# Windowed pooling mix, layer norm and top-4 mixture-of-experts with final norm

A Trainium2 kernel in raw Bass, and a series of changes to it. Each change is traced through the code, then its result is given.

The kernel mixes windowed differences of the input, normalises the result into `x1_t`, stores it to `x1_rows` and, scaled by `ALPHA`, to `sum_rows`, and routes each token to four of 32 experts. A dynamic loop over `jobs` then runs on the engines: sync streams weights and biases, scalar and vector or gpsimd split operands into high and low parts, the tensor engine multiplies, and gpsimd gathers token rows and accumulates results into `sum_rows`. A last phase loads `sum_rows` into `fin`, normalises it with `ln2` and stores `out`. Explicit semaphores order the engines and the DMAs. The buffers made by `place` share one SBUF region, which holds the mixing data first, then the rings `w_hi` and `w_lo`, then `fin` and `gb2`.

## The inputs

The reference program's inputs, by name, type and shape:

~~~text
x: float32 [1, 1024, 1024]
pool_w: float32 [1, 4, 256, 256]
pool_scale: float32 [1, 1024]
sc_w_in: float32 [0, 1024, 3072]
sc_conv_w: float32 [0, 3, 1024]
sc_w_out: float32 [0, 1024, 1024]
cf_w_in: float32 [0, 1024, 2048]
cf_b_in: float32 [0, 2048]
cf_dw_w: float32 [0, 31, 1024]
cf_dw_b: float32 [0, 1024]
cf_ln_g: float32 [0, 1024]
cf_ln_b: float32 [0, 1024]
cf_w_out: float32 [0, 1024, 1024]
cf_b_out: float32 [0, 1024]
mix_ln_g: float32 [1, 1024]
mix_ln_b: float32 [1, 1024]
router_w: float32 [1, 1024, 32]
router_b: float32 [1, 32]
moe_w_gu: float32 [1, 32, 1024, 2048]
moe_b_gu: float32 [1, 32, 2048]
moe_w_dn: float32 [1, 32, 1024, 1024]
moe_b_dn: float32 [1, 32, 1024]
ffn_ln_g: float32 [1, 1024]
ffn_ln_b: float32 [1, 1024]
~~~

## The kernel

This version passes the check below. Parts that the changes do not touch are left out, as marked.

~~~python
import concourse.bass as bass
from concourse import mybir
from contextlib import ExitStack
F32 = mybir.dt.float32
F32R = mybir.dt.float32r
BF16 = mybir.dt.bfloat16
I32 = mybir.dt.int32
ALU = mybir.AluOpType
ACT = mybir.ActivationFunctionType
AX = mybir.AxisListType
P = 128
D = 1024
SEQ = 1024
KD = D // P
NT = SEQ // P
GROUPS = 4
WINDOWS = (2, 4, 8, 16)
REACH = 16
HALO = (NT - 1) * REACH
EXPERTS = 32
TOPK = 4
SLOTS = 154
TAIL = SLOTS - P
QUARTERS = 4
QW = D // QUARTERS
QP = QUARTERS * TAIL
MORE = -(-SEQ // SLOTS) - 1
OVER = TOPK * SEQ // SLOTS
JOBS = EXPERTS + OVER + 2
WIDTHS = (SLOTS, 140, P)
LISTS = MORE + 3
CANDIDATES = LISTS * EXPERTS
TABLE = 64
T_ENDS = TABLE - 3
ALPHA = 2.0 ** 0.25
EPS = 1e-5
LIMIT = 7.0
SWIGLU = 1.702
FAR = 4096.0
GU = 8
DN = 4
UNITS = GU + DN
COLS = 256
LOADS = UNITS // 2
RAWS = 3
RING = 4
TILES = 2 * UNITS
HI_AHEAD, LO_AHEAD = 4, 3
POOL_LO = (3, 5)
POOL_STEPS = 11
K_IDENT, K_IOTA, K_TAKE, K_SCALE, K_OWN, K_BOFF = (
    0, P, 2 * P + QP, 2 * P + QP + 2, 2 * P + QP + 4, 2 * P + QP + 6)
K_END = K_BOFF + MORE + 2
C_BAND, C_FIRST, C_TRI = 0, GROUPS * P, 2 * GROUPS * P
C_SEG = C_TRI + P
C_LEVEL = C_SEG + NT * EXPERTS
C_UNDER = C_LEVEL + CANDIDATES
C_ECODE = C_UNDER + CANDIDATES
C_BCODE = C_ECODE + CANDIDATES
C_PIDX = C_BCODE + CANDIDATES
C_TOK = C_PIDX + 1
C_END = C_TOK + 3 * NT
def pool_n(job, n):
    return job * POOL_STEPS + n
def lo_count(pool, job, unit):
    own = [u for u in range(UNITS) if (u in POOL_LO) == pool]
    return job * len(own) + len([u for u in own if u <= unit])
def build_program(nc, x, w_mix, mix_scale, ln1, ln2, router_w, router_b, w_gu, w_dn, biases, keep, consts,
                  halo, out):
    x1_rows = nc.dram_tensor("x1_rows", [SEQ + SLOTS, D], F32).ap()
    sum_rows = nc.dram_tensor("sum_rows", [SEQ + SLOTS, D], F32).ap()
    x1_quarters, sum_quarters = (t.rearrange("r (q n) -> (r q) n", n=QW) for t in (x1_rows, sum_rows))
    ctx = ExitStack()
    with ctx:
        def sb(name, shape, dt=F32):
            return ctx.enter_context(nc.sbuf_tensor(name, shape, dt))
        def sem(name):
            return ctx.enter_context(nc.semaphore(name))
# ... lines 79 to 82 left out
        x_rows = sb("x_rows", [P, 2, D])
        x_parts = sb("x_parts", [P, KD, 2, SLOTS], F32R)
        act = sb("act", [P, KD, SLOTS])
        act_parts = sb("act_parts", [P, KD, 2, SLOTS], F32R)
        half = sb("half", [P, 2, 2, SLOTS])
        inner = sb("inner", [P, 2, 2, SLOTS])
        sig = sb("sig", [P, 2, SLOTS])
        up_gate = sb("up_gate", [P, 2, SLOTS])
        y_cols = sb("y_cols", [P, 2, 2, P])
        y_tail = sb("y_tail", [P, 2, DN, TAIL])
        y_rows = sb("y_rows", [P, 2, D])
        onehot = sb("onehot", [P, NT, P + QP], BF16)
# ... lines 95 to 110 left out
        x1_t = sb("x1_t", [P, 2, D])
        gb1 = sb("gb1", [P, 2, D])
        rw = sb("rw", [P, KD, EXPERTS])
        rb = sb("rb", [EXPERTS, 1])
# ... lines 115 to 117 left out
        halo_diff = x_rows[:, 0, 0:KD * HALO].rearrange("p (k n) -> p k n", n=HALO)
        mv = sb("mv", [P, 3, 18])
        sum_t = y_rows
        def place(name, shape, dt, offset):
            size = 4
            for n in shape[1:]:
                size *= n
            assert offset + size <= region
            return nc.alloc_sbuf_tensor_at(name, shape, dt, offset=region_at + offset)
        w_hi = place("w_hi", [P, RING, KD, 2, P], F32R, 0)
        w_lo = place("w_lo", [P, RING, KD, 2, P], F32R, region // 2)
        kb = 1024
        x_t = place("x_t", [P, NT, D], F32, 0)
        wm = place("wm", [P, KD, 2 * P], F32, 32 * kb)
        diffs = [place("diff", [P, KD, P], F32, 40 * kb), act[:, :, 0:P]]
        res = place("res", [P, 2, D], F32, 44 * kb)
        x1_cols = place("x1_cols", [P, KD, P], F32, 52 * kb)
        scale_b = place("scale_b", [P, D], F32, 56 * kb)
        fin = place("fin", [P, NT, D], F32, 0)
        gb2 = place("gb2", [P, 2, D], F32, 32 * kb)
        big, eq, cs, sel, ex = (place(n, [P, NT, EXPERTS], F32, (56 + i) * kb)
                                    for i, n in enumerate(("big", "eq", "cs", "sel", "ex")))
        lgt = place("lgt", [EXPERTS, P], F32, 62 * kb)
        top = sb("top", [P, NT, 8])
        per = sb("per", [P, 4, NT])
        in_four = sb("in_four", [P, NT, TOPK])
        mask = sb("mask", [P, NT, EXPERTS], BF16)
        cnt = sb("cnt", [P, EXPERTS])
        is_job, nth, term = (place(n, [P, LISTS, EXPERTS], F32, (48 + 2 * i) * kb)
                             for i, n in enumerate(("is_job", "nth", "term")))
        code = sb("code", [P, 2])
        ends = sb("ends", [P, 3])
        pair = [ctx.enter_context(nc.psum_tensor(f"pair{i}", [P, 2, 512], F32)) for i in range(4)]
        bank = [p[:, i] for p in pair for i in range(2)]
        unit_banks, ub, tb, dispatch_bank, rank_bank = pair[0:2], bank[0:4], bank[4:6], bank[6], bank[7]
        tail_bank = rank_bank
        s_band, s_kc, s_wm, s_gb, s_rw = sem("s_band"), sem("s_kc"), sem("s_wm"), sem("s_gb"), sem("s_rw")
        s_halo_in = sem("s_halo_in")
# ... lines 156 to 161 left out
        s_res = sem("s_res")
        s_dve = sem("s_dve")
        s_var = sem("s_var")
        s_std = sem("s_std")
        s_nrm = sem("s_nrm")
        s_xn = sem("s_xn")
        s_gx = sem("s_gx")
# ... lines 169 to 192 left out
        s_in = sem("s_in")
        s_ug = sem("s_ug")
        s_sig = sem("s_sig")
        s_act = sem("s_act")
        s_ahi, s_alo = sem("s_ahi"), sem("s_alo")
        s_ytr = sem("s_ytr")
        s_yrow = sem("s_yrow")
        s_col = sem("s_col")
        s_hot = sem("s_hot")
        s_disp = sem("s_disp")
        s_val = sem("s_val")
        s_pool = sem("s_pool")
        s_gat = [sem("s_gat_main"), sem("s_gat_tail")]
        s_xtr = sem("s_xtr")
        s_xhi, s_xlo = sem("s_xhi"), sem("s_xlo")
        s_bias, s_bcur = sem("s_bias"), sem("s_bcur")
        s_sum = [sem("s_sum_main"), sem("s_sum_tail")]
        s_fin = [sem(f"s_fin{i}") for i in range(NT)]
        s_gb2, s_out = sem("s_gb2"), sem("s_out")
        block = ctx.enter_context(nc.Block())
        def wait(eng, s, value):
            if not isinstance(value, int) or value > 0:
                eng.wait_ge(s, value)
        def apart(eng):
            eng.sem_inc(s_apart, 1)
        def of(job, unit):
            return (job + 1, unit - UNITS) if unit >= UNITS else (job, unit)
        def tile_n(j, u, t):
            return j * TILES + 2 * u + t + 1
        def out_of(j, u):
            return j * UNITS + 2 + u + 1
        def added(j):
            return j * 16 + 32
        def y_turned(j, i):
            return j * 4 + i + 2
        def rows_out(j):
            return j * 3 + 2
        def x_piece(part, piece):
            if piece == 0:
                return x_parts[:, :, part, P:SLOTS].rearrange("p (q h) s -> p h q s", h=2)
            return x_parts[:, 4 * piece - 4:4 * piece, part, 0:P]
        def turned(piece):
            if piece == 0:
                return tail_bank[:, 0:2 * QP].rearrange("p (h q s) -> p h q s", h=2, q=QUARTERS)
            return tb[piece - 1].rearrange("p (k s) -> p k s", k=4)
        def wait_raw(eng, job, unit):
            load = unit // 2
            eng.wait_ge(s_raw[load % RAWS], (job * (LOADS // RAWS) + load // RAWS + 1) * 16)
        def wait_lo(eng, job, unit):
            pool = unit in POOL_LO
            eng.wait_ge(s_lo[pool], lo_count(pool, job, unit))
        def unit_of_raw(t, unit):
            v = t[:, unit // 2 % RAWS, :, unit % 2 * COLS:(unit % 2 + 1) * COLS]
            if unit < GU:
                return v.rearrange("p k (n t) -> p k t n", t=2)
            return v.rearrange("p k (t n) -> p k t n", t=2)
        def lo_part(eng, job, unit):
            eng.wait_ge(s_hi, job * UNITS + unit + 1)
            r = unit % RING
            eng.tensor_tensor(w_lo[:, r], unit_of_raw(raw, unit), w_hi[:, r].bitcast(F32), ALU.subtract)\
               .then_inc(s_lo[unit in POOL_LO], 1)
        @block.sync
        def _(sp):
            def load_weights(e, load):
                slot = load % RAWS
                if load < GU // 2:
                    src = w_gu[e, :, load * 2 * COLS:(load + 1) * 2 * COLS]
                else:
                    src = w_dn[e, :, (load - GU // 2) * 2 * COLS:(load - GU // 2 + 1) * 2 * COLS]
                sp.dma_start(raw[:, slot], src.rearrange("(k p) n -> p k n", p=P)).then_inc(s_raw[slot], 16)
            sp.dma_start(x_t[:, 0], x[0:P, :]).then_inc(s_x[0], 16)
            sp.dma_start(cc[:, 0:C_TRI], consts[:, 0:C_TRI]).then_inc(s_band, 16)
            sp.dma_start(wm[:, :, :], w_mix.rearrange("(k p) n -> p k n", p=P)).then_inc(s_wm, 16)
            sp.dma_start(scale_b[:, :], mix_scale.to_broadcast((P, D))).then_inc(s_wm, 16)
            sp.dma_start(halo_band, halo.rearrange("p (g n) -> p g n", n=HALO)).then_inc(s_halo_in, 16)
            for i in range(NT - 1):
                sp.dma_start(halo_x[i * REACH:(i + 1) * REACH, :], x[(i + 1) * P - REACH:(i + 1) * P, :])\
                  .then_inc(s_halo_in, 16)
            sp.dma_start(x_t[:, 1], x[P:2 * P, :]).then_inc(s_x[1], 16)
            sp.dma_start(kc[:, :], keep).then_inc(s_kc, 16)
            sp.dma_start(x_t[:, 2], x[2 * P:3 * P, :]).then_inc(s_x[2], 16)
            sp.dma_start(cc[:, C_TRI:C_END], consts[:, C_TRI:C_END]).then_inc(s_kc, 16)
            for i in range(2):
                sp.dma_start(gb1[:, i], ln1[i:i + 1, :].to_broadcast((P, D))).then_inc(s_gb, 16)
            sp.dma_start(rw[:, :, :], router_w.rearrange("(k p) n -> p k n", p=P)).then_inc(s_rw, 16)
            sp.dma_start(rb[:, :], router_b.rearrange("o e -> e o")).then_inc(s_rw, 16)
            for i in range(3, NT):
                sp.dma_start(x_t[:, i], x[i * P:(i + 1) * P, :]).then_inc(s_x[i], 16)
            sp.wait_ge(s_zero, 1)
            zeros = x_rows[:, 1]
            sp.dma_start(x1_rows[SEQ:SEQ + P, :], zeros).then_inc(s_gb2, 16)
            sp.dma_start(x1_rows[SEQ + P:SEQ + SLOTS, :], zeros[0:TAIL]).then_inc(s_gb2, 16)
            load_weights(0, 0)
            sp.dma_start(bias_next[:, :], biases[0]).then_inc(s_bias, 16)
            for i in range(NT):
                sp.wait_ge(s_x1, i + 1)
                sp.dma_start(x1_rows[i * P:(i + 1) * P, :], x1_t[:, i % 2]).then_inc(s_st[i % 2], 16)
                sp.wait_ge(s_ax, i + 1)
                sp.dma_start(sum_rows[i * P:(i + 1) * P, :], sum_t[:, i % 2]).then_inc(s_st[i % 2], 16)
                if i in (1, 3):
                    load_weights(0, i // 2 + 1)
            sp.wait_ge(s_tab, 2)
            jobs = sp.value_load(table[0:1, 0, TABLE - 1:TABLE], min_val=EXPERTS, max_val=JOBS)
            with sp.Fori(0, jobs) as j:
                for q in range(LOADS):
                    if q % RAWS == 0:
                        nxt = q // RAWS
                        e = sp.value_load(table[0:1, 0, bass.ds(j + nxt, 1)], min_val=0, max_val=EXPERTS - 1)
                    for unit in (2 * q, 2 * q + 1):
                        wait_lo(sp, j, unit)
                        apart(sp)
                    load_weights(e, (q + RAWS) % LOADS)
                    if q == RAWS:
                        sp.wait_ge(s_bcur, j * 3 + 3)
                        apart(sp)
                        sp.dma_start(bias_next[:, :], biases[e]).then_inc(s_bias, 16)
            for s in s_sum:
                sp.wait_ge(s, added(jobs))
                apart(sp)
            sp.wait_ge(s_hi, jobs * UNITS + HI_AHEAD)
            apart(sp)
            sp.wait_ge(s_lo[0], lo_count(False, jobs, LO_AHEAD - 1))
            apart(sp)
            sp.wait_ge(s_tile, jobs * TILES)
            apart(sp)
            for i in range(NT):
                sp.dma_start(fin[:, i], sum_rows[i * P:(i + 1) * P, :]).then_inc(s_fin[i], 16)
                if i < 2:
                    sp.dma_start(gb2[:, i], ln2[i:i + 1, :].to_broadcast((P, D))).then_inc(s_gb2, 16)
            for i in range(NT):
                sp.wait_ge(s_x1, NT + i + 1)
                sp.dma_start(out[i * P:(i + 1) * P, :], fin[:, i]).then_inc(s_out, 16)
            sp.wait_ge(s_out, 16 * NT)
            for i in range(RAWS):
                sp.wait_ge(s_raw[i], jobs * (LOADS // RAWS) * 16 + 16)
            apart(sp)
            sp.wait_ge(s_bias, jobs * 16 + 16)
            apart(sp)
        @block.tensor
        def _(pe):
            def windows(i):
                pe.wait_ge(s_x[i], 16)
                for half in range(2):
                    if i > 0:
                        pe.wait_ge(s_diffc, 2 * i - 1 + half)
                    for c in range(4 * half, 4 * half + 4):
                        b = (C_FIRST if i == 0 else C_BAND) + c // 2 * P
# ... lines 340 to 347 left out
            def halo_windows():
                pe.wait_ge(s_halo_in, NT * 16)
                for c in range(KD):
                    last = pe.matmul(tb[c // 4][:, c % 4 * HALO:(c % 4 + 1) * HALO], halo_x[:, c * P:(c + 1) * P],
                                     halo_band[:, c // 2], start=True, stop=True)
                last.then_inc(s_halo, 1)
            def mix(i):
                for half in range(2):
                    pe.wait_ge(s_diffc, 2 * i + half + 1)
                    if i > 0:
                        pe.wait_ge(s_res, 2 * i - 1 + half)
                    for g in (2 * half, 2 * half + 1):
                        for k in range(2):
                            last = pe.matmul(ub[2 + half][:, g % 2 * 256:(g % 2 + 1) * 256],
                                             diffs[i % 2][:, 2 * g + k], wm[:, 2 * g + k], start=k == 0, stop=k == 1)
                    last.then_inc(s_h, 1)
            def turn_x1(i):
                pe.wait_ge(s_x1, i + 1)
                for half in range(2):
                    if i > 0:
                        pe.wait_ge(s_trc[half], i)
                    for c in range(4):
                        k = 4 * half + c
                        last = pe.transpose(tb[half][:, c * P:(c + 1) * P], x1_t[:, i % 2, k * P:(k + 1) * P], ident)
                    last.then_inc(s_tr, 1)
            def logits(i):
                if i > 0:
                    pe.wait_ge(s_lgc, i)
                for k in range(KD):
                    if k % 4 == 0:
                        pe.wait_ge(s_trc[k // 4], i + 1)
                    last = pe.matmul(rank_bank[0:EXPERTS, 0:P], rw[:, k], x1_cols[:, k],
                                     start=k == 0, stop=k == KD - 1)
                last.then_inc(s_lg, 1)
            def turn_logits(i):
                pe.wait_ge(s_lgc, i + 1)
                pe.transpose(dispatch_bank[:, i * EXPERTS:(i + 1) * EXPERTS], lgt[:, :], ident[0:EXPERTS, 0:EXPERTS])\
                  .then_inc(s_back, 1)
# ... lines 386 to 418 left out
            def dispatch(job):
                pe.wait_ge(s_hot, job + 1)
                wait(pe, s_val, job)
                for part, m in ((0, P), (1, QP)):
                    for i in range(NT):
                        last = pe.matmul(dispatch_bank[0:m, 8 * part:8 * part + 6], onehot[:, i, part * P:part * P + m],
                                         slot_src[:, i], start=i == 0, stop=i == NT - 1)
                last.then_inc(s_disp, 1)
# ... lines 427 to 492 left out
            def run_job(j, width):
                for u in range(UNITS):
                    products(j, u, width)
                    if u == 0:
                        turn_y(j - 1, DN - 1)
                    if u == 2:
                        dispatch(j + 1)
                    if u == GU - 1:
                        turn_x(j + 1)
                    if u > GU:
                        turn_y(j, u - GU - 1)
# ... lines 504 to 511 left out
        def _(ac):
            def hi_part(job, unit):
                wait_raw(ac, job, unit)
                ac.activation(w_hi[:, unit % RING], unit_of_raw(raw, unit), ACT.Copy).then_inc(s_hi, 1)
            def copy_diff(i):
                for half in range(2):
                    ac.wait_ge(s_diff, 2 * i + half + 1)
                    if i > 1:
                        ac.wait_ge(s_h, 2 * i - 3 + half)
                    ac.activation(diffs[i % 2][:, 4 * half:4 * half + 4], ub[half].rearrange("p (a b) -> p a b", b=P),
                                  ACT.Copy).then_inc(s_diffc, 1)
            def normalise(n, src):
                ac.wait_ge(s_var, n + 1)
                m = mv[:, n % 3]
                ac.activation(m[:, 15:16], m[:, 14:15], ACT.Sqrt).then_inc(s_std, 1)
                ac.wait_ge(s_nrm, n + 1)
                ac.activation(src, src, ACT.Identity, scale=m[:, 16:17], bias=m[:, 17:18]).then_inc(s_xn, 1)
            def store_sum(i):
                ac.wait_ge(s_x1, i + 1)
                if i >= 2:
                    ac.wait_ge(s_st[i % 2], i // 2 * 32)
                ac.activation(sum_t[:, i % 2], x1_t[:, i % 2], ACT.Copy, scale=ALPHA).then_inc(s_ax, 1)
            def copy_x1(i):
                ac.wait_ge(s_tr, 2 * i + 1)
                if i > 0:
                    ac.wait_ge(s_lg, i)
                ac.activation(x1_cols[:, 0:4].rearrange("p a b -> p (a b)"), tb[0], ACT.Copy)\
                  .then_inc(s_trc[0], 1)
            def copy_logits(i):
                ac.wait_ge(s_lg, i + 1)
                if i > 0:
                    ac.wait_ge(s_back, i)
                else:
                    ac.wait_ge(s_rw, 32)
                ac.activation(lgt[:, :], rank_bank[0:EXPERTS, 0:P], ACT.Identity, bias=rb[:, :]).then_inc(s_lgc, 1)
# ... lines 547 to 564 left out
            def copy_x(job):
                for piece in range(3):
                    ac.wait_ge(s_xtr, job * 3 + piece + 1)
                    ac.activation(x_piece(0, piece), turned(piece), ACT.Copy).then_inc(s_xhi, 1)
# ... lines 569 to 586 left out
                def split_act(u):
                    ac.wait_ge(s_act, j * GU + u + 1)
                    ac.activation(act_parts[:, u, 0], act[:, u], ACT.Copy).then_inc(s_ahi, 1)
                def second_half(u, t):
                    ac.wait_ge(s_tile, tile_n(j, u, t))
                    b = t * KD + u if u < GU else 2 * KD + 2 * (u - GU) + t
                    ac.activation(half[:, u % 2, t], ub[u % 2 * 2 + t][:, SLOTS:2 * SLOTS],
                                  ACT.Identity, bias=bias_cur[:, b:b + 1]).then_inc(s_half, 1)
                def gate_sigmoid(u):
                    ac.wait_ge(s_in, j * 2 * GU + 2 * u + 1)
                    ac.activation(sig[:, u % 2], inner[:, u % 2, 0], ACT.Sigmoid, scale=SWIGLU).then_inc(s_sig, 1)
# ... lines 598 to 620 left out
        def _(ve):
            done = [0]
            def then_wait(ins):
                done[0] += 1
                ins.then_inc(s_dve, 1)
                ve.wait_ge(s_dve, done[0])
            def norm_stats(n, halves):
                m = mv[:, n % 3]
                for half in range(2):
                    last = ve.bn_stats(m[:, 6 * half:6 * half + 6], halves[half])
                then_wait(last)
                then_wait(ve.bn_aggr(m[:, 12:14], m[:, 0:12]))
                ve.tensor_scalar(m[:, 14:15], m[:, 13:14], EPS, None, ALU.add).then_inc(s_var, 1)
            def norm_scale(n):
                m = mv[:, n % 3]
                ve.wait_ge(s_std, n + 1)
                then_wait(ve.reciprocal(m[:, 16:17], m[:, 15:16]))
                ve.tensor_scalar(m[:, 17:18], m[:, 12:13], m[:, 16:17], -1.0, ALU.mult, ALU.mult).then_inc(s_nrm, 1)
            ve.memset(x_rows[:, 1], 0.0).then_inc(s_zero, 1)
            ve.memset(y_cols[:, 1], 0.0).then_inc(s_zero, 1)
            ve.memset(y_tail[:, :, :, :], 0.0).then_inc(s_zero, 1)
            ve.wait_ge(s_wm, 32)
            ve.tensor_tensor(wm[:, :, :].rearrange("p (g k) n -> p g k n", k=2),
                             wm[:, :, :].rearrange("p (g k) n -> p g k n", k=2),
                             scale_b[:, :].rearrange("p (g o n) -> p g o n", g=GROUPS, o=1)
                             .to_broadcast((P, GROUPS, 2, 256)), ALU.mult).then_inc(s_scaled, 1)
            ve.wait_ge(s_halo, 1)
            for h in range(2):
# ... lines 649 to 651 left out
            def fixed_parts():
                ve.wait_ge(s_kc, 32)
                ve.tensor_copy(tri[:, 0], cc[:, C_TRI:C_TRI + P]).then_inc(s_zero, 1)
                ve.memset(tri[:, 1], 1.0).then_inc(s_zero, 1)
                ve.tensor_copy(slot_src[:, :, 0:3],
                               cc[:, C_TOK:C_TOK + 3 * NT].rearrange("p (i c) -> p i c", c=3)).then_inc(s_zero, 1)
            def residual(i):
# ... lines 659 to 661 left out
                for half in range(2):
                    ve.wait_ge(s_h, 2 * i + half + 1)
                    cols = slice(half * 512, half * 512 + 512)
                    ve.scalar_tensor_tensor(res[:, i % 2, cols], x_t[:, i, cols], ALPHA, ub[2 + half],
                                            ALU.mult, ALU.add).then_inc(s_res, 1)
                ve.wait_ge(s_res, 2 * i + 2)
                norm_stats(i, [res[:, i % 2, 0:512], res[:, i % 2, 512:1024]])
            def times_g(i):
                ve.wait_ge(s_xn, i + 1)
                if i >= 2:
                    ve.wait_ge(s_st[i % 2], i // 2 * 32)
                    ve.wait_ge(s_tr, 2 * i - 2)
                    ve.wait_ge(s_ax, i - 1)
                ve.tensor_tensor(x1_t[:, i % 2], res[:, i % 2], gb1[:, 0], ALU.mult).then_inc(s_gx, 1)
            def copy_x1(i):
                ve.wait_ge(s_tr, 2 * i + 2)
                if i > 0:
                    ve.wait_ge(s_lg, i)
                ve.tensor_copy(x1_cols[:, 4:8].rearrange("p a b -> p (a b)"), tb[1]).then_inc(s_trc[1], 1)
# ... lines 681 to 702 left out
            ve.tensor_tensor(eq[:, :, :], logits, fourth.to_broadcast(whole), ALU.is_equal)
            then_wait(ve.tensor_tensor(in_four[:, :, :], top[:, :, 0:TOPK], fourth.to_broadcast((P, NT, TOPK)),
                                       ALU.is_equal))
            ve.tensor_tensor(ex[:, :, :], logits, top[:, :, 0:1].to_broadcast(whole), ALU.subtract).then_inc(s_ex, 1)
            line = lambda t: t[:, :, :].rearrange("p i e -> p (i e)")
            ve.tensor_reduce(per[:, 1], in_four[:, :, :], AX.X, ALU.add)
            then_wait(ve.tensor_tensor_scan(line(cs), cc[:, C_SEG:C_SEG + NT * EXPERTS], line(eq), 0.0, ALU.mult, ALU.add))
            ve.tensor_tensor(big[:, :, :], logits, fourth.to_broadcast(whole), ALU.is_gt)
            then_wait(ve.tensor_tensor(cs[:, :, :], cs[:, :, :],
                                       per[:, 1].rearrange("p (i o) -> p i o", o=1).to_broadcast(whole), ALU.is_le))
            then_wait(ve.tensor_tensor(cs[:, :, :], cs[:, :, :], eq[:, :, :], ALU.mult))
            ve.tensor_tensor(mask[:, :, :], cs[:, :, :], big[:, :, :], ALU.add).then_inc(s_mask, 1)
            ve.wait_ge(s_mask, 1)
            ve.wait_ge(s_ex, 2)
            ve.tensor_tensor(ex[:, :, :], ex[:, :, :], mask[:, :, :], ALU.mult)
            then_wait(ve.tensor_scalar(sel[:, :, :], mask[:, :, :], -FAR, FAR, ALU.mult, ALU.add))
            then_wait(ve.tensor_reduce(per[:, 2], ex[:, :, :], AX.X, ALU.add))
            then_wait(ve.reciprocal(per[:, 3], per[:, 2]))
            then_wait(ve.tensor_tensor(ex[:, :, :], ex[:, :, :],
                                       per[:, 3].rearrange("p (i o) -> p i o", o=1).to_broadcast(whole), ALU.mult))
# ... lines 723 to 732 left out
            def hot(job):
                ve.wait_ge(s_col, job + 1)
                if not (isinstance(job, int) and job == 0):
                    ve.wait_ge(s_disp, job)
                shape = (P, NT, P + QP)
                ve.tensor_tensor(onehot[:, :, :],
                                 rank_col[:, :].rearrange("p (i o) -> p i o", o=1).to_broadcast(shape),
                                 kc[:, K_IOTA:K_IOTA + P + QP].rearrange("p (o s) -> p o s", o=1).to_broadcast(shape),
                                 ALU.is_equal).then_inc(s_hot, 1)
            def slot_values(job):
                ve.wait_ge(s_disp, job + 1)
                if not (isinstance(job, int) and job == 0):
                    ve.wait_ge(s_pool, pool_n(job - 1, 9))
                ve.tensor_copy(slot_val[:, :, :],
                               dispatch_bank[:, 0:16].rearrange("p (c n) -> p c n", n=8)[:, :, 0:6]).then_inc(s_val, 1)
            def x_lo_part(job):
                for piece in range(3):
                    ve.wait_ge(s_xhi, job * 3 + piece + 1)
                    ve.tensor_tensor(x_piece(1, piece), turned(piece), x_piece(0, piece).bitcast(F32), ALU.subtract)\
                      .then_inc(s_xlo, 1)
# ... lines 753 to 756 left out
            of_consts = lambda c: cc[:, c:c + CANDIDATES].rearrange("p (l e) -> p l e", e=EXPERTS)
            tokens = cnt[:, :].rearrange("p (o e) -> p o e", o=1).to_broadcast(lists)
            ve.tensor_tensor(is_job[:, :, :], tokens, of_consts(C_LEVEL), ALU.is_gt)
            then_wait(ve.tensor_tensor(term[:, :, :], tokens, of_consts(C_UNDER), ALU.is_gt))
            then_wait(ve.tensor_tensor(is_job[:, :, :], is_job[:, :, :], term[:, :, :], ALU.subtract))
            then_wait(ve.memset(flat(term), 1.0))
            slot_values(0)
            then_wait(ve.tensor_tensor_scan(flat(nth), flat(term), flat(is_job), 0.0, ALU.mult, ALU.add))
            for n, last_list in enumerate((MORE, MORE + 1, MORE + 2)):
                at = (last_list + 1) * EXPERTS
                last = ve.tensor_copy(ends[:, n:n + 1], flat(nth)[:, at - 1:at])
            then_wait(last)
            then_wait(ve.tensor_scalar(flat(nth), flat(nth), cc[:, C_PIDX:C_PIDX + 1], None, ALU.is_equal))
            then_wait(ve.tensor_tensor(flat(is_job), flat(is_job), flat(nth), ALU.mult))
            for n, c in ((0, C_ECODE), (1, C_BCODE)):
                then_wait(ve.tensor_tensor(flat(term), flat(is_job), cc[:, c:c + CANDIDATES], ALU.mult))
                then_wait(ve.tensor_reduce(code[:, n:n + 1], flat(term), AX.X, ALU.add))
            ve.tensor_scalar(code[:, 1:2], code[:, 1:2], float(MORE + 1), None, ALU.add).then_inc(s_code, 1)
            for n in (1, 2):
                then_wait(ve.tensor_scalar(per[:, 0, 0:1], ends[:, n - 1:n], 1.0, None, ALU.add))
                then_wait(ve.tensor_tensor(ends[:, n:n + 1], ends[:, n:n + 1], per[:, 0, 0:1], ALU.max))
            ve.wait_ge(s_row, 1)
# ... lines 779 to 785 left out
            with ve.Fori(0, jobs) as j:
                def lo_next(u):
                    job, unit = of(j, u + LO_AHEAD)
                    if unit not in POOL_LO:
                        lo_part(ve, job, unit)
                def whole(u, *to):
                    ve.wait_ge(s_half, tile_n(j, u, 1))
                    at = 0
                    for t in to:
                        cols = slice(at, at + t.shape[-1])
                        last = ve.tensor_tensor(t, unit_banks[u % 2][:, :, cols], half[:, u % 2, :, cols], ALU.add)
                        at += t.shape[-1]
                    last.then_inc(s_out_of, 1)
                ve.wait_ge(s_bias, j * 16 + 16)
                ve.tensor_copy(bias_cur[:, 0:KD], bias_next[:, 0:KD]).then_inc(s_bcur, 1)
                ve.tensor_copy(bias_cur[:, 2 * KD:3 * KD], bias_next[:, 2 * KD:3 * KD]).then_inc(s_bcur, 1)
                ve.tensor_scalar(bias_cur[:, KD:2 * KD], bias_next[:, KD:2 * KD], 1.0, None, ALU.add).then_inc(s_bcur, 1)
                for u in range(UNITS):
                    if u == 3:
# ... lines 805 to 807 left out
                    if u < GU:
                        g, v = inner[:, u % 2, 0], inner[:, u % 2, 1]
                        whole(u, inner[:, u % 2])
                        ve.wait_ge(s_out_of, out_of(j, u))
                        ve.tensor_scalar(g, g, LIMIT, None, ALU.min).then_inc(s_in, 1)
                        ve.tensor_scalar(v, v, 1.0 + LIMIT, 1.0 - LIMIT, ALU.min, ALU.max).then_inc(s_in, 1)
                        ve.wait_ge(s_in, j * 2 * GU + 2 * u + 2)
                        ve.tensor_tensor(up_gate[:, u % 2], v, g, ALU.mult).then_inc(s_ug, 1)
                        if u < GU - 1:
                            lo_next(u)
                        if u == 0:
                            hot(j + 1)
                        ve.wait_ge(s_sig, j * GU + u + 1)
                        ve.wait_ge(s_ug, j * GU + u + 1)
                        ve.tensor_tensor(act[:, u], up_gate[:, u % 2], sig[:, u % 2], ALU.mult).then_inc(s_act, 1)
                    else:
                        i = u - GU
                        ve.wait_ge(s_ytr, y_turned(j, i - 2) if i >= 2 else y_turned(j - 1, DN - 1))
                        whole(u, y_cols[:, i % 2], y_tail[:, :, i])
                    if u >= GU - 1:
                        lo_next(u)
            ve.wait_ge(s_gb2, 64)
            for i in range(NT + 2):
                if i < NT:
                    ve.wait_ge(s_fin[i], 16)
                    norm_stats(NT + i, [fin[:, i, 0:512], fin[:, i, 512:1024]])
                if 0 < i <= NT:
                    norm_scale(NT + i - 1)
                if i > 1:
                    ve.wait_ge(s_xn, NT + i - 1)
                    ve.tensor_tensor(fin[:, i - 2], fin[:, i - 2], gb2[:, 0], ALU.mult).then_inc(s_gx, 1)
        @block.gpsimd
        def _(po):
            po.wait_ge(s_zero, 1)
            for part, m in ((0, P), (1, TAIL)):
                po.dma_start(sum_rows[SEQ + part * P:SEQ + part * P + m, :], x_rows[0:m, 1]).then_inc(s_sum[part], 16)
            po.wait_ge(s_gb, 32)
            for i in range(NT):
                po.wait_ge(s_gx, i + 1)
                po.tensor_tensor(x1_t[:, i % 2], x1_t[:, i % 2], gb1[:, 1], ALU.add).then_inc(s_x1, 1)
            po.wait_ge(s_kc, 32)
            po.wait_ge(s_zero, 6)
            def columns(job, e, b):
                if not (isinstance(job, int) and job == 0):
                    po.wait_ge(s_disp, job)
                    apart(po)
                po.tensor_copy(slot_src[:, :, 3:6], gate3[:, :, bass.ds(e, 1), :].rearrange("p i o n -> p i (o n)"))\
                  .then_inc(s_pool, 1)
                po.wait_ge(s_pool, pool_n(job, 1))
                po.tensor_tensor(rank_col[:, :].rearrange("p (i o) -> p i o", o=1), rank[:, :, bass.ds(e, 1)],
                                 kc[:, bass.ds(K_BOFF + b, 1)].rearrange("p (a o) -> p a o", o=1).to_broadcast((P, NT, 1)),
                                 ALU.subtract).then_inc(s_col, 1)
            def rows(job):
                n = [1]
                def count(*instructions):
                    for ins in instructions:
                        n[0] += 1
                        ins.then_inc(s_pool, 1)
                    po.wait_ge(s_pool, pool_n(job, n[0]))
                    apart(po)
                if not isinstance(job, int):
                    for s in s_sum:
                        po.wait_ge(s, added(job - 1))
                    apart(po)
                count(po.tensor_copy(idx_cur[:, :], idx_next[:, :]),
                      po.tensor_copy(gate_cur[:, :], gate_next[:, :]))
                po.wait_ge(s_val, job + 1)
                v = lambda c: slot_val[:, :, c:c + 1].rearrange("p c o -> p (c o)")
                k = lambda c: kc[:, c:c + 2]
                count(po.tensor_tensor(tiny[:, 0], v(2), k(K_TAKE), ALU.mult),
                      po.tensor_tensor(tiny[:, 1], v(0), v(1), ALU.add),
                      po.tensor_tensor(tiny[:, 2], v(3), v(4), ALU.add))
                count(po.tensor_tensor(tiny[:, 0], k(K_OWN), tiny[:, 0], ALU.subtract),
                      po.tensor_tensor(tiny[:, 1], tiny[:, 1], k(K_SCALE), ALU.mult),
                      po.tensor_tensor(gate_next[:, :], tiny[:, 2], v(5), ALU.add))
                count(po.tensor_tensor(tiny[:, 1], tiny[:, 0], tiny[:, 1], ALU.add))
                count(po.tensor_copy(idx_next[:, :], tiny[:, 1]))
                assert n[0] == POOL_STEPS
                wait(po, s_xtr, job * 3)
                apart(po)
                for part, src, m, n in ((0, x1_rows, P, D), (1, x1_quarters, QP, QW)):
                    po.indirect_dma_start(out=x_rows[0:m, part, 0:n], out_offset=None, in_=src[:, :],
                                          in_offset=bass.IndirectOffsetOnAxis(ap=idx_next[0:m, part:part + 1], axis=0))\
                      .then_inc(s_gat[part], 16)
            def add_rows(j):
                po.wait_ge(s_yrow, rows_out(j))
                for part in range(2):
                    po.wait_ge(s_sum[part], j * 16 + 16)
                apart(po)
                for part, to, m, n in ((0, sum_rows, P, D), (1, sum_quarters, QP, QW)):
                    po.indirect_dma_start(out=to[:, :],
                                          out_offset=bass.IndirectOffsetOnAxis(ap=idx_cur[0:m, part:part + 1], axis=0),
                                          in_=y_rows[0:m, part, 0:n], in_offset=None, compute_op=ALU.add)\
                      .then_inc(s_sum[part], 16)
            po.tensor_copy(idx_next[:, :], kc[:, K_OWN:K_OWN + 2]).then_inc(s_init, 1)
            po.memset(gate_next[:, :], 0.0).then_inc(s_init, 1)
            po.wait_ge(s_init, 2)
            po.wait_ge(s_route, 1)
            columns(0, 0, 0)
            for s in s_st:
                po.wait_ge(s, NT // 2 * 32)
            for s in s_sum:
                po.wait_ge(s, 16)
            po.wait_ge(s_gb2, 32)
            rows(0)
            po.wait_ge(s_tab, 2)
            jobs = po.value_load(table[0:1, 0, TABLE - 1:TABLE], min_val=EXPERTS, max_val=JOBS)
            with po.Fori(0, jobs) as j:
                e = po.value_load(table[0:1, 0, bass.ds(j + 1, 1)], min_val=0, max_val=EXPERTS - 1)
                b = po.value_load(table[0:1, 1, bass.ds(j + 1, 1)], min_val=0, max_val=MORE + 1)
                columns(j + 1, e, b)
                def act_lo(u):
                    po.wait_ge(s_ahi, j * GU + u + 1)
                    po.tensor_tensor(act_parts[:, u, 1], act[:, u], act_parts[:, u, 0].bitcast(F32), ALU.subtract)\
                      .then_inc(s_alo, 1)
                for u in range(UNITS):
                    job, unit = of(j, u + LO_AHEAD)
                    if u == 4:
                        rows(j + 1)
                    if u == GU:
                        act_lo(u - 1)
                    if unit in POOL_LO:
                        lo_part(po, job, unit)
                    if 0 < u < GU:
                        act_lo(u - 1)
                    if u == 1:
                        add_rows(j)
            add_rows(jobs)
            po.wait_ge(s_gb2, 64)
            for i in range(NT):
                po.wait_ge(s_gx, NT + i + 1)
                po.tensor_tensor(fin[:, i], fin[:, i], gb2[:, 1], ALU.add).then_inc(s_x1, 1)
def constants():
    import numpy as np
    f = np.float32
    t = np.arange(P)
    row, col = t[:, None], t[None, :]
    parts = []
    for first in (False, True):
        for w in WINDOWS:
            n = np.minimum(col + 1, w) if first else np.full((1, P), w)
            parts.append(((row <= col) & (row > col - w)) / n - (row == col))
    parts.append(row < col)
    parts.append(np.tile((np.arange(NT * EXPERTS) % EXPERTS != 0)[None], (P, 1)))
    lists, e = np.divmod(np.arange(CANDIDATES), EXPERTS)
    level = np.select([lists == 0, lists <= MORE, lists == MORE + 1], [WIDTHS[1], SLOTS * lists, WIDTHS[2]], -1)
    under = np.select([lists <= MORE, lists == MORE + 1], [SEQ, WIDTHS[1]], WIDTHS[2])
    level[(e == 0) & (lists == 0)] = -1
    level[(e == 0) & (lists > MORE)] = SEQ
    under[(e == 0) & (lists > MORE)] = SEQ
    part = np.where(lists <= MORE, lists, 0)
    parts += [np.tile(v[None], (P, 1)) for v in (level, under, e, part - (MORE + 1))]
# ... lines 960 to 963 left out
    assert consts.shape == (P, C_END)
    r, c = np.arange(HALO)[:, None], np.arange(HALO)[None, :]
    halo = np.concatenate([(r // REACH == c // REACH) * (r % REACH - REACH > c % REACH - w) / w for w in WINDOWS],
                          1).astype(f)
    own, own_tail = SEQ + row, SEQ + P + row % TAIL
    keep = np.concatenate([
        np.eye(P), np.tile(col, (P, 1)), np.tile(P + col[:, :QP] % TAIL, (P, 1)),
        own, QUARTERS * own_tail, np.full((P, 1), 1), np.full((P, 1), QUARTERS),
        own, QUARTERS * own_tail + row // TAIL,
        np.tile(SLOTS * np.arange(MORE + 2)[None], (P, 1))], 1).astype(f)
    assert keep.shape == (P, K_END)
    assert JOBS <= T_ENDS - 1 and (MORE + 1) * SLOTS >= SEQ
    return np.ascontiguousarray(consts), np.ascontiguousarray(keep), halo
def kernel(x, pool_w, pool_scale, sc_w_in, sc_conv_w, sc_w_out, cf_w_in, cf_b_in, cf_dw_w, cf_dw_b, cf_ln_g,
           cf_ln_b, cf_w_out, cf_b_out, mix_ln_g, mix_ln_b, router_w, router_b, moe_w_gu, moe_b_gu, moe_w_dn,
# ... lines 979 to 985 left out
    arrays = {
# ... lines 987 to 989 left out
        "ln1": np.concatenate([np.asarray(mix_ln_g), np.asarray(mix_ln_b)]),
        "ln2": np.concatenate([np.asarray(ffn_ln_g), np.asarray(ffn_ln_b)]),
        "router_w": np.asarray(router_w)[0],
        "router_b": np.asarray(router_b),
# ... lines 994 to 1002 left out
    args = [nc.dram_tensor(n, a.shape, mybir.dt.from_np(a.dtype), kind="ExternalInput").ap()
            for n, a in arrays.items()]
    out = nc.dram_tensor("out", (SEQ, D), F32, kind="ExternalOutput").ap()
    build_program(nc, *args, out)
    r = run_bass_kernel_spmd(nc, [arrays], core_ids=[0])
    return np.asarray(r.results[0]["out"]).reshape(1, SEQ, D)
~~~

## The check

Each version is built for the chip and then run in the instruction-level simulator with its race detector on. The run must end, and the outputs must be finite and agree with the reference within bounds. A version can fail by a data race (a PSUM bank conflict among them), a semaphore race, a deadlock, NaN or inf, wrong values, a read of memory that it has not written, or a refusal by the build. The simulator fills memory that was never written with NaN and refuses most reads of bytes that still belong to an earlier tile.

## Change 1, to the kernel above

~~~diff
--- before.py
+++ after.py
@@ -134,7 +134,7 @@
         x1_cols = place("x1_cols", [P, KD, P], F32, 52 * kb)
         scale_b = place("scale_b", [P, D], F32, 56 * kb)
         fin = place("fin", [P, NT, D], F32, 0)
-        gb2 = place("gb2", [P, 2, D], F32, 32 * kb)
+        gb2 = gb1
         big, eq, cs, sel, ex = (place(n, [P, NT, EXPERTS], F32, (56 + i) * kb)
                                     for i, n in enumerate(("big", "eq", "cs", "sel", "ex")))
         lgt = place("lgt", [EXPERTS, P], F32, 62 * kb)
@@ -208,6 +208,7 @@
         s_bias, s_bcur = sem("s_bias"), sem("s_bcur")
         s_sum = [sem("s_sum_main"), sem("s_sum_tail")]
         s_fin = [sem(f"s_fin{i}") for i in range(NT)]
+        s_own = sem("s_own")
         s_gb2, s_out = sem("s_gb2"), sem("s_out")
         block = ctx.enter_context(nc.Block())
         def wait(eng, s, value):
@@ -280,8 +281,8 @@
                 sp.dma_start(x_t[:, i], x[i * P:(i + 1) * P, :]).then_inc(s_x[i], 16)
             sp.wait_ge(s_zero, 1)
             zeros = x_rows[:, 1]
-            sp.dma_start(x1_rows[SEQ:SEQ + P, :], zeros).then_inc(s_gb2, 16)
-            sp.dma_start(x1_rows[SEQ + P:SEQ + SLOTS, :], zeros[0:TAIL]).then_inc(s_gb2, 16)
+            sp.dma_start(x1_rows[SEQ:SEQ + P, :], zeros).then_inc(s_own, 16)
+            sp.dma_start(x1_rows[SEQ + P:SEQ + SLOTS, :], zeros[0:TAIL]).then_inc(s_own, 16)
             load_weights(0, 0)
             sp.dma_start(bias_next[:, :], biases[0]).then_inc(s_bias, 16)
             for i in range(NT):
@@ -291,6 +292,8 @@
                 sp.dma_start(sum_rows[i * P:(i + 1) * P, :], sum_t[:, i % 2]).then_inc(s_st[i % 2], 16)
                 if i in (1, 3):
                     load_weights(0, i // 2 + 1)
+            for i in range(2):
+                sp.dma_start(gb2[:, i], ln2[i:i + 1, :].to_broadcast((P, D))).then_inc(s_gb2, 16)
             sp.wait_ge(s_tab, 2)
             jobs = sp.value_load(table[0:1, 0, TABLE - 1:TABLE], min_val=EXPERTS, max_val=JOBS)
             with sp.Fori(0, jobs) as j:
@@ -317,8 +320,6 @@
             apart(sp)
             for i in range(NT):
                 sp.dma_start(fin[:, i], sum_rows[i * P:(i + 1) * P, :]).then_inc(s_fin[i], 16)
-                if i < 2:
-                    sp.dma_start(gb2[:, i], ln2[i:i + 1, :].to_broadcast((P, D))).then_inc(s_gb2, 16)
             for i in range(NT):
                 sp.wait_ge(s_x1, NT + i + 1)
                 sp.dma_start(out[i * P:(i + 1) * P, :], fin[:, i]).then_inc(s_out, 16)
@@ -826,16 +827,33 @@
                         whole(u, y_cols[:, i % 2], y_tail[:, :, i])
                     if u >= GU - 1:
                         lo_next(u)
-            ve.wait_ge(s_gb2, 64)
+            ve.wait_ge(s_gb2, 32)
+            def mark(ins):
+                done[0] += 1
+                ins.then_inc(s_dve, 1)
+                return done[0]
             for i in range(NT + 2):
+                m, before = mv[:, (NT + i) % 3], mv[:, (NT + i - 1) % 3]
                 if i < NT:
                     ve.wait_ge(s_fin[i], 16)
-                    norm_stats(NT + i, [fin[:, i, 0:512], fin[:, i, 512:1024]])
-                if 0 < i <= NT:
-                    norm_scale(NT + i - 1)
+                    ve.bn_stats(m[:, 0:6], fin[:, i, 0:512])
+                    stats = mark(ve.bn_stats(m[:, 6:12], fin[:, i, 512:1024]))
                 if i > 1:
                     ve.wait_ge(s_xn, NT + i - 1)
                     ve.tensor_tensor(fin[:, i - 2], fin[:, i - 2], gb2[:, 0], ALU.mult).then_inc(s_gx, 1)
+                if i < NT:
+                    ve.wait_ge(s_dve, stats)
+                    variance = mark(ve.bn_aggr(m[:, 12:14], m[:, 0:12]))
+                if 0 < i <= NT:
+                    ve.wait_ge(s_std, NT + i)
+                    inverse = mark(ve.reciprocal(before[:, 16:17], before[:, 15:16]))
+                if i < NT:
+                    ve.wait_ge(s_dve, variance)
+                    ve.tensor_scalar(m[:, 14:15], m[:, 13:14], EPS, None, ALU.add).then_inc(s_var, 1)
+                if 0 < i <= NT:
+                    ve.wait_ge(s_dve, inverse)
+                    ve.tensor_scalar(before[:, 17:18], before[:, 12:13], before[:, 16:17], -1.0, ALU.mult, ALU.mult)\
+                      .then_inc(s_nrm, 1)
         @block.gpsimd
         def _(po):
             po.wait_ge(s_zero, 1)
@@ -908,7 +926,7 @@
                 po.wait_ge(s, NT // 2 * 32)
             for s in s_sum:
                 po.wait_ge(s, 16)
-            po.wait_ge(s_gb2, 32)
+            po.wait_ge(s_own, 32)
             rows(0)
             po.wait_ge(s_tab, 2)
             jobs = po.value_load(table[0:1, 0, TABLE - 1:TABLE], min_val=EXPERTS, max_val=JOBS)
@@ -933,7 +951,7 @@
                     if u == 1:
                         add_rows(j)
             add_rows(jobs)
-            po.wait_ge(s_gb2, 64)
+            po.wait_ge(s_gb2, 32)
             for i in range(NT):
                 po.wait_ge(s_gx, NT + i + 1)
                 po.tensor_tensor(fin[:, i], fin[:, i], gb2[:, 1], ALU.add).then_inc(s_x1, 1)
~~~

The change makes `gb2` an alias of `gb1`, loads `ln2` before the job loop, counts the zero-row stores on a new `s_own`, and interleaves the final normalisation's vector steps across tiles. Two things are to be checked: whether every reader of `gb1` has finished before the `ln2` loads write it, and whether each reordered step waits for the `mv` values it reads or overwrites.

Vector reads `gb1[:, 0]` in `times_g(i)` and raises `s_gx`; gpsimd waits `po.wait_ge(s_gx, i + 1)`, adds `gb1[:, 1]` and raises `s_x1`. Sync's store loop ends with `s_x1` at 8, so all sixteen reads are over when it issues the `ln2` loads. Those two loads raise `s_gb2` to 32 and the zero stores raise `s_own` to 32, so each wait needs both of its DMAs.

In the final loop `bn_aggr` waits for `stats`, and the two `bn_stats` run in vector's FIFO order. `m[:, 14:15]` waits for `variance`, `reciprocal` for `s_std` at NT + i, and `before[:, 17:18]` for `inverse`. Slot (NT + i) % 3 last held tile NT + i - 3. From i = 3, trip i - 1 has waited for `s_xn` at NT + i - 2, so scalar is done with it; tiles 5 to 7 ended before `s_x1` reached 8.

Trip i waits on scalar for `s_std` at NT + i and `s_xn` at NT + i - 1, which rest on `s_var` and `s_nrm` from trip i - 1. Every wait can be met.

Verdict: it passes the check.

Result: the version passed the check.

## Change 2, to the kernel above

~~~diff
--- before.py
+++ after.py
@@ -933,7 +933,7 @@
                     if u == 1:
                         add_rows(j)
             add_rows(jobs)
-            po.wait_ge(s_gb2, 64)
+            po.wait_ge(s_gb2, 32)
             for i in range(NT):
                 po.wait_ge(s_gx, NT + i + 1)
                 po.tensor_tensor(fin[:, i], fin[:, i], gb2[:, 1], ALU.add).then_inc(s_x1, 1)
~~~

The change lowers the count of `s_gb2` that gpsimd waits for before its final additions from 64 to 32. Two things are to be checked: whether the wait on `s_gx` before each addition orders it after the load of `gb2[:, 1]`, and whether a count of 32 on `s_gb2`, which four DMAs raise, is one that gpsimd may safely wait for there.

Gpsimd reads `gb2[:, 1]` only after `po.wait_ge(s_gx, NT + i + 1)`, and the first such count is 9. `times_g` supplies counts 1 to 8; count 9 comes from vector's final multiplication, which stands behind `ve.wait_ge(s_gb2, 64)`. Four DMAs of 16 raise `s_gb2`, so 64 needs all four in full, the load of `gb2[:, 1]` included. Every addition is ordered after that load through vector.

Before `rows(0)` gpsimd has already passed `po.wait_ge(s_gb2, 32)`. Sync issues the `ln2` loads only after `s_sum` reaches `added(jobs)`, which is jobs * 16 + 32. Gpsimd's zero store gives 16 of that, the loop's trips give jobs * 16, and `add_rows(jobs)` gives the last 16.

So the `ln2` loads cannot start before gpsimd has passed its first wait, and the zero stores alone satisfy it. The second wait for 32 follows `add_rows(jobs)` on the same engine, finds a count already known, and orders nothing further. Vector's 64 still covers the last increments.

Verdict: it passes the check.

Result: the version passed the check.

## Change 3, on top of change 1

~~~diff
--- before.py
+++ after.py
@@ -926,7 +926,7 @@
                 po.wait_ge(s, NT // 2 * 32)
             for s in s_sum:
                 po.wait_ge(s, 16)
-            po.wait_ge(s_own, 32)
+            po.wait_ge(s_gb2, 32)
             rows(0)
             po.wait_ge(s_tab, 2)
             jobs = po.value_load(table[0:1, 0, TABLE - 1:TABLE], min_val=EXPERTS, max_val=JOBS)
~~~

The change makes gpsimd wait for `s_gb2` instead of `s_own` before `rows(0)`. Two things are to be checked: whether sync reaches the `ln2` loads that raise `s_gb2` without needing anything that follows this wait on gpsimd, and whether the zero stores to `x1_rows[SEQ:SEQ + SLOTS]` are known to have landed before `rows(0)` gathers from `x1_rows`.

Sync issues the `ln2` loads right after its store loop, whose last waits want `s_x1` and `s_ax` at 8. Just before the edited line gpsimd has waited for both `s_st` at `NT // 2 * 32`, which is 128, so all sixteen stores were issued. No wait separates the last store from the loads, so `s_gb2` reaches 32.

The zero stores precede those loads in sync's queue. By the Trainium skill's DMA page a completion increment lands after every earlier write of its SDMA engine, and a 128-partition load uses all 16 engines. At 32 the zero rows have landed, and the gather reads them correctly.

The fault is `s_own`. The version it starts from gave it two increments of 16 and one wait, and the edit replaces that wait. The tail store has 26 rows, so 13 engines and the issuing sequencer make up its 16 counts. The program ends with no engine ordered after the sequencer's three, which is a semaphore race. The gathered rows are still right; the fault is the unwaited `s_own`.

Verdict: it fails with a semaphore race.

Result: the version failed with a semaphore race.

~~~text
SemaphoreRace: The program ends on core 0 but no engine of the core is ordered after these semaphore increments. Wait for each on core 0 before the program ends (a plain Pool drain also waits for Pool's own DMAs):
  semaphore $186 s_own: SP (I-97) (incremented it to 32)
~~~

## Change 4, to the kernel above

~~~diff
--- before.py
+++ after.py
@@ -134,7 +134,7 @@
         x1_cols = place("x1_cols", [P, KD, P], F32, 52 * kb)
         scale_b = place("scale_b", [P, D], F32, 56 * kb)
         fin = place("fin", [P, NT, D], F32, 0)
-        gb2 = place("gb2", [P, 2, D], F32, 32 * kb)
+        gb2 = gb1
         big, eq, cs, sel, ex = (place(n, [P, NT, EXPERTS], F32, (56 + i) * kb)
                                     for i, n in enumerate(("big", "eq", "cs", "sel", "ex")))
         lgt = place("lgt", [EXPERTS, P], F32, 62 * kb)
~~~

The change makes `gb2` another name for `gb1` instead of a buffer placed at `32 * kb`, and leaves the loads and waits as they were. Two things are to be checked: whether the last reads of `gb1` by vector and gpsimd are ordered before the `ln2` loads write it, and whether `s_gb2` at 64 still guards every final read of `gb2`.

`gb1` is read by vector in `times_g(i)`, which raises `s_gx`, and by gpsimd's addition of `gb1[:, 1]`, which waits for `s_gx` at i + 1 and raises `s_x1`. Sync's store loop waits `sp.wait_ge(s_x1, i + 1)` up to 8. At 8 all eight additions have completed, and with them the eight multiplications they waited for. The `ln2` loads come later still on sync, after the job loop, so they write `gb1` when these reads are over. Both names stand for a [P, 2, D] buffer outside the region that `fin` uses.

Four DMAs of 16 raise `s_gb2`: two zero stores and two `ln2` loads. `ve.wait_ge(s_gb2, 64)` and `po.wait_ge(s_gb2, 64)` stand before the final reads, and 64 needs every one of the four.

The earlier `po.wait_ge(s_gb2, 32)` can be met by the zero stores alone. Sync issues the `ln2` loads only after `s_sum` reaches `added(jobs)`, whose last 16 come from `add_rows(jobs)`, behind that wait on gpsimd. Each count keeps one meaning.

Verdict: it passes the check.

Result: the version passed the check.

## Change 5, on top of change 1

~~~diff
--- before.py
+++ after.py
@@ -320,6 +320,8 @@
             apart(sp)
             for i in range(NT):
                 sp.dma_start(fin[:, i], sum_rows[i * P:(i + 1) * P, :]).then_inc(s_fin[i], 16)
+                if i < 2:
+                    sp.dma_start(gb2[:, i], ln2[i:i + 1, :].to_broadcast((P, D))).then_inc(s_gb2, 16)
             for i in range(NT):
                 sp.wait_ge(s_x1, NT + i + 1)
                 sp.dma_start(out[i * P:(i + 1) * P, :], fin[:, i]).then_inc(s_out, 16)
~~~

The change loads `ln2` into `gb2` a second time, among the `fin` loads after the job loop, and leaves the waits on `s_gb2` at 32. Two things are to be checked: whether the second writes of `gb2` are ordered against the final reads by vector and gpsimd, and whether every wait on `s_gb2` still covers all the loads its reader depends on.

Sync now issues `fin[:, 0]`, `gb2[:, 0]`, `fin[:, 1]`, `gb2[:, 1]`, `fin[:, 2]` in that order, each over 128 partitions and so on all 16 SDMA engines. Vector first reads `gb2[:, 0]` in trip i = 2, after `ve.wait_ge(s_fin[i], 16)` for `fin[:, 2]`. The Trainium skill's DMA page says that a completion increment lands only after every earlier write of its engine, so 16 counts on `s_fin[2]` put both reloads before that read. Gpsimd's first addition waits for `s_gx` at 9, raised by that multiplication, so it too follows.

`s_gb2` now gets 64, and vector and gpsimd wait for 32. Before the reloads sync waits for `s_hi` at `jobs * UNITS + HI_AHEAD`, which scalar raises after `wait_raw` on weight loads issued behind the first pair, also on 16 engines. The first pair's 32 counts and writes have therefore landed when the second pair is issued.

So 32 always means the first pair, and `s_fin[2]` covers the second pair's writes and counts.

Verdict: it passes the check.

Result: the version passed the check.

## Change 6, on top of change 4

~~~diff
--- before.py
+++ after.py
@@ -291,6 +291,8 @@
                 sp.dma_start(sum_rows[i * P:(i + 1) * P, :], sum_t[:, i % 2]).then_inc(s_st[i % 2], 16)
                 if i in (1, 3):
                     load_weights(0, i // 2 + 1)
+            for i in range(2):
+                sp.dma_start(gb2[:, i], ln2[i:i + 1, :].to_broadcast((P, D))).then_inc(s_gb2, 16)
             sp.wait_ge(s_tab, 2)
             jobs = sp.value_load(table[0:1, 0, TABLE - 1:TABLE], min_val=EXPERTS, max_val=JOBS)
             with sp.Fori(0, jobs) as j:
@@ -317,8 +319,6 @@
             apart(sp)
             for i in range(NT):
                 sp.dma_start(fin[:, i], sum_rows[i * P:(i + 1) * P, :]).then_inc(s_fin[i], 16)
-                if i < 2:
-                    sp.dma_start(gb2[:, i], ln2[i:i + 1, :].to_broadcast((P, D))).then_inc(s_gb2, 16)
             for i in range(NT):
                 sp.wait_ge(s_x1, NT + i + 1)
                 sp.dma_start(out[i * P:(i + 1) * P, :], fin[:, i]).then_inc(s_out, 16)
@@ -827,12 +827,16 @@
                     if u >= GU - 1:
                         lo_next(u)
             ve.wait_ge(s_gb2, 64)
+            def mark(ins):
+                done[0] += 1
+                ins.then_inc(s_dve, 1)
+                return done[0]
             for i in range(NT + 2):
+                m, before = mv[:, (NT + i) % 3], mv[:, (NT + i - 1) % 3]
                 if i < NT:
                     ve.wait_ge(s_fin[i], 16)
-                    norm_stats(NT + i, [fin[:, i, 0:512], fin[:, i, 512:1024]])
-                if 0 < i <= NT:
-                    norm_scale(NT + i - 1)
+                    ve.bn_stats(m[:, 0:6], fin[:, i, 0:512])
+                    stats = mark(ve.bn_stats(m[:, 6:12], fin[:, i, 512:1024]))
                 if i > 1:
                     ve.wait_ge(s_xn, NT + i - 1)
                     ve.tensor_tensor(fin[:, i - 2], fin[:, i - 2], gb2[:, 0], ALU.mult).then_inc(s_gx, 1)
~~~

The change moves the `ln2` loads into `gb2` ahead of the job loop and replaces the final loop's `norm_stats` and `norm_scale` calls with two `bn_stats`, the second of them marked. Two things are to be checked: whether all reads of `gb1` end before the moved loads write its bytes, and whether `s_var` and `s_nrm` still receive every increment that `normalise` waits for.

`times_g` and gpsimd's additions are the readers of `gb1`, and sync passes `s_x1` at 8 before the moved loads, so the bytes are free. But these loads raise `s_gb2`, as the two zero stores do. In the version it starts from they followed sync's wait for `s_sum` at `added(jobs)`. Now no wait on sync separates them from gpsimd's `po.wait_ge(s_gb2, 32)` before `rows(0)`.

Four DMAs can thus feed that count. A completion increment lands after every earlier write of its SDMA engine, so the `s_st` counts that gpsimd has waited for follow the zero stores' engine counts. But the 26-row tail store uses 13 engines, and its other three counts are written by the issuing sequencer, which that order does not cover. `ln2` counts can stand in for those three, so 32 no longer names the zero stores. The wait is a semaphore race.

The final loop has a second fault. `s_var` stands at 8 and nothing printed there raises `s_var` or `s_nrm`; `normalise(8)` waits for `s_var` at 9, and vector in trip 2 for `s_xn` at 9. That deadlock lies behind the job loop, while gpsimd's wait stands ahead of it and is met first.

Verdict: it fails with a semaphore race.

Result: the version failed with a semaphore race.

~~~text
SemaphoreRace: Pool (I-3675) waits for semaphore $186 s_gb2 >= 32, which can be met by SP (I-97) (incremented it to 32) and also by SP (I-135) (incremented it to 64): on hardware the wait may pass after either.
~~~
